# A change to a kernel

A Trainium2 kernel in raw Bass. Each change is traced through the code before it is run; then its result is given, and at the end why.

## The inputs

From the reference program:

~~~python
D_MODEL = 1024
BATCH = 1
SEQ = 512
DEPTH = 1
DEC_BATCH = 8
DEC_SEQ = 4
PAST_LEN = 4096
PAGE_SIZE = 128
W_MIX = 512
N_BRANCH = 4
RG_BLOCKS = 8
RG_BLOCK = W_MIX // RG_BLOCKS
RG_CONV = 4
RG_C = 8.0
CONF_CONV = 31
POOL_WINDOWS = (2, 4, 8, 16)
POOL_GROUPS = len(POOL_WINDOWS)
POOL_GW = W_MIX // POOL_GROUPS
POOL_BUF = max(POOL_WINDOWS) - 1
SC_CONV = 3
D_FF = -(-8 * D_MODEL // (3 * 256)) * 256
IN_COLS = 8 * W_MIX + N_BRANCH * D_MODEL
ALPHA = (2 * DEPTH) ** 0.25
BETA = (8 * DEPTH) ** -0.25
LN_EPS = 1e-5
kernel_name = "hybrid_rglru_conformer_pool_shortconv_decode_step"
~~~

The reference program's inputs, by name, type and shape:

~~~text
x_prompt: float32 [1, 512, 1024]
x_sample: float32 [8, 4, 1024]
state_rglru_h: float32 [1, 8, 512]
state_rglru_conv: float32 [1, 8, 3, 512]
state_conformer_conv: float32 [1, 8, 30, 512]
state_pool: float32 [1, 8, 15, 512]
state_shortconv: float32 [1, 8, 2, 512]
w_in: float32 [1, 1024, 8192]
rg_conv_w: float32 [1, 4, 512]
rg_conv_b: float32 [1, 512]
rg_w_a: float32 [1, 8, 64, 64]
rg_b_a: float32 [1, 512]
rg_w_x: float32 [1, 8, 64, 64]
rg_b_x: float32 [1, 512]
rg_lambda: float32 [1, 512]
cf_conv_w: float32 [1, 31, 512]
cf_conv_b: float32 [1, 512]
cf_ln_g: float32 [1, 512]
cf_ln_b: float32 [1, 512]
pool_w: float32 [1, 4, 128, 128]
pool_scale: float32 [1, 512]
sc_conv_w: float32 [1, 3, 512]
w_branch: float32 [1, 4, 512, 1024]
w_out: float32 [1, 1024, 1024]
ln1_g: float32 [1, 1024]
ln1_b: float32 [1, 1024]
w_ff_gate: float32 [1, 1024, 2816]
w_ff_up: float32 [1, 1024, 2816]
w_ff_down: float32 [1, 2816, 1024]
ln2_g: float32 [1, 1024]
ln2_b: float32 [1, 1024]
~~~

## The kernel

This version passes the check below. Parts that the changes do not touch are left out, as marked.

~~~python
from contextlib import ExitStack
import concourse.bass as bass
from concourse import mybir
F32 = mybir.dt.float32
F32R = mybir.dt.float32r
ALU = mybir.AluOpType
ACT = mybir.ActivationFunctionType
ds = bass.ds
P = 128
D = 1024
W = 512
SEQ = 512
B, T = 8, 4
NT = SEQ + B * T
HALF = NT // 2
FF = 2816
KD, KW, KF = D // P, W // P, FF // P
RING = 4
RG_TAPS, CF_TAPS, SC_TAPS, POOL_BUF = 4, 31, 3, 15
ALPHA = 2.0 ** 0.25
EPS = 1e-5
A_X, A_GATE, B_VAL, B_GATE, C_IN, D_B, D_C, D_H = range(8)
IN_ORDER = (B_VAL, B_GATE, D_C, D_H, D_B, C_IN, A_X, A_GATE)
GATE_COL = 8 * W
BRANCH_ORDER = (3, 2, 0, 1)
U_MIX = KW * 8
U_OUT = U_MIX + 4 * 2 * KD
U_FF = U_OUT + KD
U_DOWN = U_FF + 2 * KF
# ... lines 30 to 33 left out
V_RGB, V_BA, V_BX, V_LAM = V_RGW + 4, V_RGW + 5, V_RGW + 6, V_RGW + 7
V_CFW = V_RGW + 8
V_CFB = V_CFW + CF_TAPS
V_CFG, V_CFLB, V_PSC = V_CFB + 1, V_CFB + 2, V_CFB + 3
# ... lines 38 to 42 left out
        self.eng, self.sem, self.base, self.local = eng, sem, 0, 0
        self.start = 0
    def link(self, ins):
        ins.then_inc(self.sem, 1)
        self.local += 1
        return self.base + self.local
    def after(self, value):
        self.eng.wait_ge(self.sem, value)
    def enter(self, i, per):
        self.start += self.local if isinstance(self.base, int) else 0
        self.base, self.local, self.per = i * per + self.start, 0, per
# ... lines 54 to 56 left out
        self.base, self.local = self.start, 0
    def flush(self):
        self.start += self.local
        self.base, self.local = self.start, 0
def build(nc, i_, o_):
    with ExitStack() as ctx:
        def sem(name):
            return ctx.enter_context(nc.semaphore(name))
        CH = NT * 4
        base = (nc.sbuf_base + 63) // 64 * 64
        top = [base]
# ... lines 68 to 74 stand in the diff
            name_of[0] = name
            return nc.alloc_sbuf_tensor_at(name, shape, dt, offset=offset)
        def new(name, shape, dt):
            n = 4
            for s in shape[1:]:
                n *= s
            name_of[0] = name
            return at(name, shape, dt, take(n))
        x_hi = new("x_hi", [P, KD, NT], F32R)
# ... lines 84 to 87 left out
        at_f = take(KD * CH)
        at_s = take(4 * CH)
# ... lines 90 to 101 stand in the diff
        S = [at(f"scr{j}", [P, NT], F32, at_s + j * CH) for j in range(4)]
        y = [new(f"y{j}", [P, 2 * KW, NT], F32R) for j in range(3)]
        xc = new("xc", [P, KW, NT], F32)
        agate = new("agate", [P, KW, NT], F32)
# ... lines 106 to 124 stand in the diff
        igate = at("igate", [P, KW, NT], F32, at_y + KW * CH)
        h_rows = at("h_rows", [1 + B, W], F32, at_u + 4 * CH)
# ... lines 127 to 134 stand in the diff
        misc_tok = at("misc_tok", [M_ROWS, W], F32, at_i + 4 * D)
        conf_tok = at("conf_tok", [120, 2, W], F32, at_i + 4 * D + 4 * W)
# ... lines 137 to 140 left out
        PAD_A, PAD_B, PAD_C, PAD_D = RG_TAPS - 1, CF_TAPS - 1, POOL_BUF, SC_TAPS - 1
# ... lines 142 to 149 left out
        ax_pad = pad("ax_pad", padded(PAD_A))
        glu_pad = pad("glu_pad", padded(PAD_B))
        cin_pad = pad("cin_pad", padded(PAD_C))
        dch_pad = pad("dch_pad", padded(PAD_D))
        b_val, b_sig, d_b, d_c = (pad(n, NT) for n in ("b_val", "b_sig", "d_b", "d_c"))
        acc = [pad(f"acc{j}", padded(PAD_C)) for j in range(2)]
        main = ctx.enter_context(nc.psum_tensor("main", [P, 4, 512], F32))
        aux = ctx.enter_context(nc.psum_tensor("aux", [P, 4, 512], F32))
        def slot(s):
            return main[:, 2 * s:2 * s + 2, 0:HALF]
        def aslot(s):
            return aux[:, 2 * s:2 * s + 2, 0:HALF]
        def halves(ap):
            return ap.rearrange("p (h n) -> p h n", h=2)
        def steps(ap):
            return ap.rearrange("p (b t) -> p b t", b=B)
        def pr(buf, w, first, n=SEQ):
            return buf[:, first:first + n]
        def sa(buf, w, first, n=T, b0=0, b1=B):
            return steps(buf[:, w + SEQ:w + SEQ + B * (w + T)])[:, b0:b1, first:first + n]
# ... lines 170 to 182 left out
        unit_done = sem("unit_done")
        tile_out = [sem("tile_out0"), sem("tile_out1")]
        glu_made, db_used, cin_used, ax_used = map(
            sem, ("glu_made", "db_used", "cin_used", "ax_used"))
        tails_taken, tails_out, tails_stored = sem("tails_taken"), sem("tails_out"), sem("tails_stored")
# ... lines 188 to 190 left out
        yd_ready = sem("yd_ready")
        side_done, side_out = sem("side_done"), sem("side_out")
        yc_ready, sqrt_ready = sem("yc_ready"), sem("sqrt_ready")
        yc_split = sem("yc_split")
        ya_ready, yb_ready = sem("ya_ready"), sem("yb_ready")
        h_turned, h_copied = sem("h_turned"), sem("h_copied")
        bsq_ready, bvar_ready, bstd_ready, bnorm_ready, bsig_ready = map(
            sem, ("bsq_ready", "bvar_ready", "bstd_ready", "bnorm_ready", "bsig_ready"))
        merged_ready = sem("merged_ready")
        r_ready, rsq_ready, stat_done = sem("r_ready"), sem("rsq_ready"), sem("stat_done")
        var_ready, std_ready = sem("var_ready"), sem("std_ready")
# ... lines 202 to 209 stand in the diff
        w_out = i_["w_out"].rearrange("a (k p) n -> p (a k) n", p=P)
        w_g = i_["w_ff_gate"].rearrange("a (k p) n -> p (a k) n", p=P)
# ... lines 212 to 215 left out
        o_x = o_["y_prompt"].rearrange("a (j p) d -> p (a j) d", p=P)
        o_s = o_["y_sample"].rearrange("b t d -> (b t) d")
        def rows2(ap):
            return ap.rearrange("a b w -> (a b) w")
# ... lines 220 to 223 left out
        def _(sp):
            nc.disable_value_cache = True
            def unit(u, s, src):
                if not (isinstance(u, int) and u < RING):
                    sp.wait_ge(w_lo_ready, u - (RING - 1))
                sp.dma_start(raw[s][:, 0:src.shape[1], :], src).then_inc(raw_landed[s], 16)
# ... lines 230 to 252 left out
            for q, n in enumerate(BRANCH_ORDER):
                with sp.Fori(1, KD // 2 + 1) as i_1:
                    i = i_1 - 1
                    for mm in range(2):
# ... lines 257 to 262 stand in the diff
                    unit(i * RING + (U_OUT + m), m, w_out[:, :, ds(i * (RING * P) + m * P, P)])
            with sp.Fori(1, KF // 2 + 1) as i_1:
                i = i_1 - 1
                for mm in range(2):
# ... lines 267 to 272 stand in the diff
                    k = 0
                    for part, n in enumerate(DOWN_SPLIT):
# ... lines 275 to 291 stand in the diff
        def _(pool):
            pool.memset(ident[:, :], 0.0).then_inc(consts, 1)
            pool.wait_ge(consts, 1)
            pool.affine_select(out=ident[:, :], in_=ident[:, :], compare_op=ALU.not_equal, fill=1.0,
                               base=0, pattern=[[-1, P]], channel_multiplier=1).then_inc(ident_ready, 1)
            pool.memset(sm_raw[:, :, :], 0.0).then_inc(sm_zeroed, 1)
            pool.memset(ones[:, :], 1.0).then_inc(consts, 1)
            pool.memset(glu_pad[:, 0:PAD_B], 0.0).then_inc(glu_made, 1)
            pool.memset(dch_pad[:, 0:PAD_D], 0.0)
# ... lines 301 to 306 stand in the diff
                window = 2 << c
                for j in range(c):
# ... lines 309 to 312 left out
            pool.memset(d_b[:, 0:1], 0.0).then_inc(db_used, 1)
# ... lines 314 to 332 left out
            for k in range(KD):
                pool.wait_ge(x1_hi_ready, k + 1)
                pool.tensor_tensor(x_lo[:, k, :], merged[:, k, :], x_hi[:, k, :].bitcast(F32),
                                   ALU.subtract).then_inc(x1_lo_ready, 1)
            with pool.Fori(0, 2 * KF // RING) as i:
                for u in range(RING):
                    lo(i * RING + (U_FF + u), u, 8)
# ... lines 340 to 345 stand in the diff
            def hi(u, s):
                act.wait_ge(raw_landed[s], (u // RING) * 16 + 16 if isinstance(u, int) else u_quot(u, s))
                act.activation(w_hi[s][:, :, :], raw[s][:, :, :], ACT.Copy).then_inc(w_hi_ready, 1)
# ... lines 349 to 380 left out
            for g in range(2):
                act.wait_ge(turned, KD + 3 + g)
                act.activation(confT[:, 2 * g:2 * g + 2, :],
                               main[:, 2 + g, 0:480].rearrange("p (c n) -> p c n", c=2), ACT.Copy)\
                   .then_inc(conf_ready if g == 0 else tile_out[1], 1)
# ... lines 386 to 388 left out
            for u in range(1, RING):
                hi(u, u)
            act.wait_ge(lam_ready, 1)
# ... lines 392 to 431 stand in the diff
                act.activation(st_p[:, :], aux[0:30, 1, 0:4 * P], ACT.Copy)
                act.activation(st_ax[:, :], aux[0:24, 2, 0:P], ACT.Copy)
                act.activation(st_sc[:, :], aux[0:16, 2, P:2 * P], ACT.Copy).then_inc(tails_out, 1)
                act.wait_ge(tails_out, c + 2)
                cols = ds(c * P, P)
                for dst, r0, r1, src in (
                        ("sample_cf", 0, 120, st_s[:, 0:P]), ("sample_cf", 120, 240, st_s[:, P:2 * P]),
                        ("sample_pool", 0, 120, st_s[:, 2 * P:3 * P]),
                        ("prompt_rgc", 0, 3, st_p[27:30, 0:P]), ("prompt_cf", 0, 30, st_p[:, P:2 * P]),
                        ("prompt_pool", 0, 15, st_p[15:30, 2 * P:3 * P]),
# ... lines 442 to 448 stand in the diff
                hi(u + RING, s)
# ... lines 450 to 466 stand in the diff
                                       scale=miscT[:, c, V_PSC:V_PSC + 1]).then_inc(side_out, 1)
                        act.wait_ge(side_out, c + 1)
                        act.activation(Y_C[:, c, :], pool_t[:, c, :], ACT.Copy).then_inc(yc_ready, 1)
                    for c in range(KW):
                        act.wait_ge(side_done, KW + 2 * c + 1)
# ... lines 472 to 476 left out
                        act.activation(halves(igate[:, c, :]), aslot(1), ACT.Sigmoid,
                                       bias=miscT[:, c, V_BX:V_BX + 1]).then_inc(side_out, 1)
                        act.wait_ge(side_out, KW + 2 * c + 1)
                        own.link(act.activation(th[:, c, :], rgate[:, :], ACT.Tanh,
                                                scale=spv[:, 7, c:c + 1]))
                    act.wait_ge(act_own, KW)
                    act.wait_ge(yc_split, KW)
# ... lines 484 to 497 stand in the diff
                act.activation(S[m % 2][:, :], merged[:, m, :], ACT.Square).then_inc(rsq_ready, 1)
            def layer_norm_tail(j):
                act.wait_ge(var_ready, j + 1)
                act.activation(S[3][:, :], S[3][:, :], ACT.Sqrt).then_inc(std_ready, 1)
                for k in range(KD):
                    act.wait_ge(norm_ready, j * KD + k + 1)
                    act.activation(merged[:, k, :], merged[:, k, :], ACT.Identity,
                                   scale=lnT[:, 16 * j + k:16 * j + k + 1],
                                   bias=lnT[:, 16 * j + 8 + k:16 * j + 9 + k]).then_inc(affine_ready, 1)
                    if j == 0:
                        act.wait_ge(affine_ready, k + 1)
                        act.activation(x_hi[:, k, :], merged[:, k, :], ACT.Copy).then_inc(x1_hi_ready, 1)
# ... lines 510 to 513 left out
            with act.Fori(0, KF // 2) as i:
                for mm in range(2):
                    u = i * 4 + (U_FF + 2 * mm)
                    act.wait_ge(unit_done, u + 1)
                    act.activation(halves(S[mm][:, :]), slot(0), ACT.Silu).then_inc(tile_out[0], 1)
                    hi(u + RING, 2 * mm)
# ... lines 520 to 537 stand in the diff
                n = len(pairs)
                for k, (wh, wl, xh, xl) in enumerate(pairs):
# ... lines 540 to 544 left out
            def unit(u, s, xs, ps_slot, first=True, last=True, n0=0, ready=None):
                pe.wait_ge(w_lo_ready, u + 1)
                n = len(xs)
                for k, (xh, xl) in enumerate(xs):
                    if ready:
                        pe.wait_ge(ready, k + 1)
                    for j, (w, x) in enumerate(((w_lo, xh), (w_hi, xl), (w_hi, xh))):
                        for h in range(2):
                            mm = pe.matmul(slot(ps_slot)[:, h, :], w[s][:, k, :],
                                           x[:, h * HALF:(h + 1) * HALF],
                                           start=(first and k == 0 and j == 0),
                                           stop=(last and k == n - 1 and j == 2))
                mm.then_inc(unit_done, 1)
# ... lines 558 to 593 left out
            pe.wait_ge(misc_ready, 1)
# ... lines 595 to 605 stand in the diff
                                              (dch_pad, PAD_D))):
                    pe.transpose(aux[0:30, 1, j * P:j * P + P], buf[:, w + SEQ - 30:w + SEQ], ident[:, :])
                pe.wait_ge(rows_packed, c + 1)
                for j in range(3):
                    pe.transpose(aux[0:120, 0, j * P:j * P + P], packed[:, 120 * j:120 * j + 120], ident[:, :])
# ... lines 611 to 616 stand in the diff
                if q == 1:
                    pe.wait_ge(sm_lo_ready, 1)
                    for j in range(3 * KW):
                        if j < KW:
                            c, t, src = j, 2 * KW + j, Y_C
                        else:
                            c = (j - KW) // 2
                            t, src = ((j - KW) % 2) * KW + c, Y_A
                        if j >= 2:
# ... lines 626 to 658 stand in the diff
                    for h in range(2):
# ... lines 660 to 671 stand in the diff
            pe.wait_ge(tile_out[0], U_FF // 2 + 1)
            unit(U_FF, 0, x_in, 0, ready=x1_lo_ready)
            pe.wait_ge(tile_out[1], U_FF // 2 + 1)
            unit(U_FF + 1, 1, x_in, 1)
            with pe.Fori(0, KF // 2 - 1) as i:
                for j in range(2):
                    t2_ = i * 2 + (U_FF // 2 + 2 + j)
                    pe.wait_ge(tile_out[0], t2_)
                    unit(i * 4 + (U_FF + 2 + 2 * j), (2 + 2 * j) % RING, x_in, 0)
                    pe.wait_ge(tile_out[1], t2_)
                    unit(i * 4 + (U_FF + 3 + 2 * j), (3 + 2 * j) % RING, x_in, 1)
            pe.wait_ge(tile_out[0], U_DOWN // 2)
# ... lines 684 to 689 stand in the diff
                k = 0
                for part, n in enumerate(DOWN_SPLIT):
                    u = U_DOWN + 3 * m + part
                    if m == 0 and part == 2:
                        pe.wait_ge(hid_lo_ready, KF)
                    unit(u, u % RING, [(h_hi[:, k + j, :], h_lo[:, k + j, :]) for j in range(n)], m % 2,
# ... lines 696 to 718 stand in the diff
            link, after = ch.link, ch.after
# ... lines 720 to 856 left out
            def product(q, i, mm):
                u = i * 4 + (U_MIX + 16 * q + 2 * mm)
                ve.wait_ge(tile_out[0], i * 2 + ((U_MIX + 16 * q) // 2 + mm + 2))
                ve.wait_ge(unit_done, u + 2)
                m = i * 2 + mm
                if q == 0:
                    ve.tensor_tensor(halves(merged[:, m, :]), slot(1), halves(sig[mm][:, :]), ALU.mult)\
                      .then_inc(tile_out[1], 1)
                    return
                ve.tensor_tensor(halves(prod[:, :]), slot(1), halves(sig[mm][:, :]), ALU.mult)\
                  .then_inc(tile_out[1], 1)
                ve.wait_ge(tile_out[1], i * 2 + ((U_MIX + 16 * q) // 2 + mm + 2))
                v = link(ve.tensor_tensor(merged[:, m, :], merged[:, m, :], prod[:, :], ALU.add))
                after(v)
                if q == 3:
                    split(merged[:, m, :], Y_C[:, m, :], Y_A[:, m, :]).then_inc(merged_ready, 1)
            def recurrence(c):
# ... lines 874 to 888 left out
                link(ve.tensor_copy(h_last[:, c, 1:1 + B],
                                    steps(s_x[:, SEQ:NT])[:, :, T - 1:T].rearrange("p b o -> p (b o)")))
# ... lines 891 to 950 stand in the diff
                    after(link(ve.tensor_tensor(merged[:, k, :], merged[:, k, :], S[2][:, :], ALU.subtract)))
# ... lines 952 to 958 stand in the diff
            with ve.Fori(0, KF // 2) as i:
                for mm in range(2):
                    f = i * 2 + mm
                    ve.wait_ge(tile_out[0], i * 2 + (U_FF // 2 + mm + 2))
                    ve.wait_ge(unit_done, i * 4 + (U_FF + 2 * mm + 2))
                    ve.tensor_tensor(halves(S[2 + mm][:, :]), slot(1), halves(S[mm][:, :]), ALU.mult)\
                      .then_inc(tile_out[1], 1)
                    ve.wait_ge(tile_out[1], i * 2 + (U_FF // 2 + mm + 2))
                    ve.wait_ge(hid_hi_ready, f + 1)
# ... lines 968 to 979 stand in the diff
PER_B = 4
# ... lines 981 to 989 left out
def kernel(**inputs):
# ... lines 991 to 994 left out
    arrays, ins, outs = {}, {}, {}
# ... lines 996 to 998 left out
        ins[name] = nc.dram_tensor(f"in_{name}", a.shape, mybir.dt.from_np(a.dtype), kind="ExternalInput").ap()
    for name, shape in _OUTS:
        outs[name] = nc.dram_tensor(f"out_{name}", shape, F32, kind="ExternalOutput").ap()
# ... lines 1002 to 1004 left out
~~~

## The check

Each version is built for the chip and then run in the instruction-level simulator with its race detector on. The run must end, and the outputs must be finite and agree with the reference within bounds. A version can fail by a data race, a semaphore race, a deadlock, NaN or inf, wrong values, a read of memory that it has not written, or a refusal by the build. The simulator fills memory that was never written with NaN and refuses most reads of bytes that still belong to an earlier tile.

## Change 1, to the kernel above

~~~diff
--- before.py
+++ after.py
@@ -68,7 +68,7 @@
         def take(nbytes):
             at = top[0]
             top[0] += (nbytes + 31) // 32 * 32
-            assert top[0] <= nc.sbuf_usable_end, (name_of[0], top[0])
+            assert top[0] <= nc.sbuf_usable_end, (name_of[0], top[0], nc.sbuf_usable_end)
             return at
         name_of = [""]
         def at(name, shape, dt, offset):
@@ -90,12 +90,16 @@
         ident = new("ident", [P, P], F32)
         ones = new("ones", [P, P], F32)
         miscT = new("miscT", [P, KW, M_ROWS], F32)
+        at_v = top[0]
         confT = new("confT", [P, KW, B * 30], F32)
         poolT = new("poolT", [P, KW, B * POOL_BUF], F32)
         lnT = new("lnT", [P, 32], F32)
         inv_count = new("inv_count", [P, KW, POOL_BUF], F32)
         widen = new("widen", [P, KW, 4], F32)
         spv = new("spv", [P, 8, KW], F32)
+        bn = new("bn", [P, SEQ // P + 1, KD, 6], F32)
+        bn_mv = new("bn_mv", [P, SEQ // P + 1, 2], F32)
+        bn_rs = new("bn_rs", [P, SEQ // P + 1, 2], F32)
         h_last = new("h_last", [P, KW, 1 + B], F32)
         at_r = top[0]
         merged = at("merged", [P, KD, NT], F32, at_f)
@@ -106,19 +110,23 @@
         bconv = new("bconv", [P, KW, NT], F32)
         sm_hi = new("sm_hi", [P, 12, P], F32R)
         sm_lo = new("sm_lo", [P, 12, P], F32R)
-        at_st = take(4 * 128 * 10 )
-        at_u = take(6 * CH)
+        at_sig = take(2 * CH)
+        at_u = take(5 * CH)
+        at_st = at_u + 4 * 400
         st_s = at("st_s", [120, 3 * P], F32, at_st)
         st_p = at("st_p", [30, 4 * P], F32, at_st + 4 * 3 * P)
         st_ax = at("st_ax", [24, P], F32, at_st + 4 * 7 * P)
         st_sc = at("st_sc", [16, P], F32, at_st + 4 * 8 * P)
-        sig = [at(f"sig{j}", [P, NT], F32, at_st + j * CH) for j in range(2)]
+        sig = [at(f"sig{j}", [P, NT], F32, at_sig + j * CH) for j in range(2)]
         sq_th = at("sq_th", [P, KW, NT], F32, at_u)
         pool_t = at("pool_t", [P, KW, NT], F32, at_u)
-        bsq = at("bsq", [P, KW, NT], F32, at_u)
+        bsq = at("bsq", [P, KW, NT], F32, at_s)
+        at_sm = at_r + 6 * KW * CH + 3 * KW * CH
+        b_mean, b_std, b_tmp = (at(n, [P, NT], F32, at_sm + j * CH)
+                                for j, n in enumerate(("b_mean", "b_std", "b_tmp")))
         packed = at("packed", [P, 400], F32, at_u)
         rgate = at("rgate", [P, NT], F32, at_u + 4 * CH)
-        prod = at("prod", [P, NT], F32, at_u + 5 * CH)
+        prod = at("prod", [P, NT], F32, at_sm + 3 * CH)
         Y_D, Y_C, Y_A = y
         at_y = at_r
         th = at("th", [P, KW, NT], F32, at_y)
@@ -127,8 +135,13 @@
         h_hi = at("h_hi", [P, KF, NT], F32R, at_r)
         h_lo = at("h_lo", [P, KF, NT], F32R, at_r + KF * CH)
         assert at_r + 2 * KF * CH <= nc.sbuf_usable_end
-        y_tok = at("y_tok", [P, SEQ // P, D], F32, at_r)
-        ys_tok = at("ys_tok", [B * T, D], F32, at_r + SEQ // P * D * 4)
+        NTILE = SEQ // P
+        r_tok = at("r_tok", [P, NTILE, D], F32, at_f)
+        at_t = at_r + 2 * KF * CH
+        rs_tok = at("rs_tok", [B * T, D], F32, at_t)
+        g_row = at("g_row", [P, D], F32, at_t + 4 * D)
+        b_row = at("b_row", [P, D], F32, at_v)
+        assert 4 * D <= 4 * KW * B * (30 + POOL_BUF) and at_t + 8 * D <= nc.sbuf_usable_end
         x_tok = at("x_tok", [P, SEQ // P, D], F32, at_y)
         at_i = at_y + SEQ // P * D * 4
         xs_tok = at("xs_tok", [B * T, D], F32, at_i)
@@ -202,8 +215,10 @@
         norm_ready, affine_ready, x1_hi_ready, x1_lo_ready = map(
             sem, ("norm_ready", "affine_ready", "x1_hi_ready", "x1_lo_ready"))
         hid_hi_ready, hid_lo_ready = map(sem, ("hid_hi_ready", "hid_lo_ready"))
-        y_turned, y_copied = sem("y_turned"), sem("y_copied")
-        ys_turned, ys_copied = sem("ys_turned"), sem("ys_copied")
+        rows_turned, rows_out = sem("rows_turned"), sem("rows_out")
+        row_vecs, bn_zero = sem("row_vecs"), sem("bn_zero")
+        bn_var, bn_std, bn_scale = sem("bn_var"), sem("bn_std"), sem("bn_scale")
+        row_normed, rows_ready, pool_rows = sem("row_normed"), sem("rows_ready"), sem("pool_rows")
         stored = sem("stored")
         w_in = i_["w_in"].rearrange("a (k p) n -> p (a k) n", p=P)
         w_br = i_["w_branch"].rearrange("a b (k p) n -> p (a b k) n", p=P)
@@ -257,6 +272,9 @@
                         u = i * 4 + (U_MIX + 16 * q + 2 * mm)
                         unit(u, 2 * mm, w_in[:, :, ds(i * (2 * P) + (GATE_COL + D * n + P * mm), P)])
                         unit(u + 1, 2 * mm + 1, w_br[:, n * KW:(n + 1) * KW, ds(i * (2 * P) + P * mm, P)])
+            sp.wait_ge(h_copied, 1)
+            sp.dma_start(rows2(o_["prompt_h"]), h_rows[0:1, :]).then_inc(stored, 16)
+            sp.dma_start(rows2(o_["sample_h"]), h_rows[1:1 + B, :]).then_inc(stored, 16)
             with sp.Fori(1, KD // RING + 1) as i_1:
                 i = i_1 - 1
                 for m in range(RING):
@@ -267,6 +285,9 @@
                     u = i * 4 + (U_FF + 2 * mm)
                     unit(u, 2 * mm, w_g[:, :, ds(i * (2 * P) + P * mm, P)])
                     unit(u + 1, 2 * mm + 1, w_u[:, :, ds(i * (2 * P) + P * mm, P)])
+            sp.wait_ge(stored, 2 * 16)
+            for dst, name in ((g_row, "ln2_g"), (b_row, "ln2_b")):
+                sp.dma_start(dst[:, :], i_[name].to_broadcast([P, D])).then_inc(row_vecs, 16)
             with sp.Fori(1, KD // 4 + 1) as i_1:
                 i = i_1 - 1
                 for m in range(4):
@@ -275,17 +296,13 @@
                         j = 3 * m + part
                         unit(i * 12 + (U_DOWN + j), j % RING, w_d[:, k:k + n, ds(i * (4 * P) + m * P, P)])
                         k += n
-            sp.wait_ge(h_copied, 1)
-            sp.dma_start(rows2(o_["prompt_h"]), h_rows[0:1, :]).then_inc(stored, 16)
-            sp.dma_start(rows2(o_["sample_h"]), h_rows[1:1 + B, :]).then_inc(stored, 16)
-            for g in range(2):
-                sp.wait_ge(y_copied, 4 * (g + 1))
-                sp.wait_ge(ys_copied, g + 1)
-                sp.dma_start(o_x[:, :, g * 512:g * 512 + 512], y_tok[:, :, g * 512:g * 512 + 512])\
-                  .then_inc(stored, 16)
-                sp.dma_start(o_s[:, g * 512:g * 512 + 512], ys_tok[:, g * 512:g * 512 + 512])\
-                  .then_inc(stored, 16)
-            sp.wait_ge(stored, 16 * 6)
+            for n, (rdy, cnt, dst, src) in enumerate((
+                    (rows_ready, 1, o_x[:, 0, :], r_tok[:, 0, :]), (rows_ready, 2, o_x[:, 1, :], r_tok[:, 1, :]),
+                    (pool_rows, 2, o_x[:, 3, :], r_tok[:, 3, :]), (rows_ready, 3, o_x[:, 2, :], r_tok[:, 2, :]),
+                    (rows_ready, 4, o_s, rs_tok[:, :]))):
+                sp.wait_ge(rdy, cnt)
+                sp.dma_start(dst, src).then_inc(stored, 16)
+            sp.wait_ge(stored, 16 * 7)
             sp.wait_ge(tails_stored, 1 + 9 * 16 * KW)
             nc.disable_value_cache = False
         @block.gpsimd
@@ -301,6 +318,7 @@
             pool.memset(cin_pad[:, 0:PAD_C], 0.0).then_inc(cin_used, 1)
             pool.memset(ax_pad[:, 0:PAD_A], 0.0).then_inc(ax_used, 1)
             pool.memset(st_s[:, :], 0.0).then_inc(tails_stored, 1)
+            pool.memset(bn_mv[:, :, :], 1.0).then_inc(bn_zero, 1)
             pool.memset(widen[:, :, :], 0.0).then_inc(consts, 1)
             pool.wait_ge(consts, 3)
             for c in range(KW):
@@ -340,6 +358,11 @@
             with pool.Fori(0, KD // 4) as i:
                 for j in range(12):
                     lo(i * 12 + (U_DOWN + j), j % RING, DOWN_SPLIT[j % 3])
+            pool.wait_ge(row_vecs, 32)
+            pool.wait_ge(row_normed, 1)
+            pool.tensor_tensor(r_tok[:, 3, :], r_tok[:, 3, :], g_row[:, :], ALU.mult).then_inc(pool_rows, 1)
+            pool.wait_ge(pool_rows, 1)
+            pool.tensor_tensor(r_tok[:, 3, :], r_tok[:, 3, :], b_row[:, :], ALU.add).then_inc(pool_rows, 1)
         @block.scalar
         def _(act):
             own = Chain(act, act_own)
@@ -392,40 +415,42 @@
             act.activation(spv[:, 1, :], spv[:, 0, :], ACT.Exp).then_inc(z_ready, 1)
             act.wait_ge(sm_landed, 5 * 16)
             act.activation(sm_hi[:, :, :], sm_raw[:, :, :], ACT.Copy).then_inc(sm_hi_ready, 1)
-            with act.Fori(0, KW) as c:
-                for idx, kind in enumerate(IN_ORDER):
-                    u = c * 8 + idx
-                    act.wait_ge(unit_done, u + 1)
-                    ps = slot(idx % 2)
-                    out_sem = tile_out[idx % 2]
-                    if kind == B_VAL:
-                        act.wait_ge(glu_made, c + 1)
-                        act.activation(halves(b_val[:, :]), ps, ACT.Copy).then_inc(out_sem, 1)
-                    elif kind == B_GATE:
-                        act.activation(halves(b_sig[:, :]), ps, ACT.Sigmoid).then_inc(out_sem, 1)
-                    elif kind == D_C:
-                        act.activation(halves(d_c[:, :]), ps, ACT.Copy).then_inc(out_sem, 1)
-                    elif kind == D_B:
-                        act.wait_ge(db_used, c + 1)
-                        act.activation(halves(d_b[:, :]), ps, ACT.Copy).then_inc(out_sem, 1)
-                    elif kind in (C_IN, A_X):
-                        buf, w, used = ((cin_pad, PAD_C, cin_used) if kind == C_IN
-                                        else (ax_pad, PAD_A, ax_used))
-                        act.wait_ge(used, c + 1)
-                        act.wait_ge(tails_taken, c + 1)
-                        a, b = ps[:, 0, :], ps[:, 1, :]
-                        act.activation(buf[:, w:w + HALF], a, ACT.Copy)
-                        act.activation(buf[:, w + HALF:w + SEQ], b[:, 0:SEQ - HALF], ACT.Copy)
-                        act.activation(sa(buf, w, w), steps(b[:, SEQ - HALF:HALF]), ACT.Copy)\
-                           .then_inc(out_sem, 1)
-                    elif kind == A_GATE:
-                        act.activation(halves(agate[:, c, :]), ps, ACT.Copy).then_inc(out_sem, 1)
-                    hi(u + RING, idx % RING)
+            def in_tile(idx, c):
+                kind = IN_ORDER[idx]
+                u = c * 8 + idx
+                act.wait_ge(unit_done, u + 1)
+                ps = slot(idx % 2)
+                out_sem = tile_out[idx % 2]
+                if kind == B_VAL:
+                    act.wait_ge(glu_made, c + 1)
+                    act.activation(halves(b_val[:, :]), ps, ACT.Copy).then_inc(out_sem, 1)
+                elif kind == B_GATE:
+                    act.activation(halves(b_sig[:, :]), ps, ACT.Sigmoid).then_inc(out_sem, 1)
+                elif kind == D_C:
+                    act.activation(halves(d_c[:, :]), ps, ACT.Copy).then_inc(out_sem, 1)
+                elif kind == D_B:
+                    act.wait_ge(db_used, c + 1)
+                    act.activation(halves(d_b[:, :]), ps, ACT.Copy).then_inc(out_sem, 1)
+                elif kind in (C_IN, A_X):
+                    buf, w, used = ((cin_pad, PAD_C, cin_used) if kind == C_IN
+                                    else (ax_pad, PAD_A, ax_used))
+                    act.wait_ge(used, c + 1)
+                    act.wait_ge(tails_taken, c + 1)
+                    a, b = ps[:, 0, :], ps[:, 1, :]
+                    act.activation(buf[:, w:w + HALF], a, ACT.Copy)
+                    act.activation(buf[:, w + HALF:w + SEQ], b[:, 0:SEQ - HALF], ACT.Copy)
+                    act.activation(sa(buf, w, w), steps(b[:, SEQ - HALF:HALF]), ACT.Copy)\
+                       .then_inc(out_sem, 1)
+                elif kind == A_GATE:
+                    act.activation(halves(agate[:, c, :]), ps, ACT.Copy).then_inc(out_sem, 1)
+                hi(u + RING, idx % RING)
+            def pack_tails(c):
                 act.wait_ge(ax_used, c + 2)
                 for (buf, w, n0, n1) in ((glu_pad, PAD_B, 0, 240), (cin_pad, PAD_C, 240, 360),
                                          (ax_pad, PAD_A, 360, 384), (dch_pad, PAD_D, 384, 400)):
                     ins = act.activation(steps(packed[:, n0:n1]), sa(buf, w, T, w), ACT.Copy)
                 ins.then_inc(rows_packed, 1)
+            def store_tails(c):
                 act.wait_ge(tails_taken, c + 2)
                 act.wait_ge(tails_stored, c * (9 * 16) + 1)
                 act.activation(st_s[:, :], aux[0:120, 0, 0:3 * P], ACT.Copy)
@@ -442,7 +467,17 @@
                         ("prompt_sc", 0, 2, st_p[28:30, 3 * P:4 * P]),
                         ("sample_rgc", 0, 24, st_ax[:, :]), ("sample_sc", 0, 16, st_sc[:, :])):
                     act.dma_start(rows3(o_[dst])[r0:r1, cols], src).then_inc(tails_stored, 16)
-            act.wait_ge(tails_stored, 1 + 9 * 16 * KW)
+            for idx in range(2):
+                in_tile(idx, 0)
+            with act.Fori(0, KW - 1) as c:
+                for idx in range(2, 8):
+                    in_tile(idx, c)
+                in_tile(0, c + 1)
+                pack_tails(c)
+                in_tile(1, c + 1)
+                store_tails(c)
+            for idx in range(2, 8):
+                in_tile(idx, KW - 1)
             def gate(u, s, mm):
                 act.wait_ge(unit_done, u + 1)
                 act.activation(halves(sig[mm][:, :]), slot(0), ACT.Sigmoid).then_inc(tile_out[0], 1)
@@ -450,17 +485,28 @@
             def used(u, s):
                 act.wait_ge(unit_done, u + 1)
                 hi(u + RING, s)
+            def pairs(q, i, tails=False):
+                u = i * 4 + (U_MIX + 16 * q)
+                gate(u, 0, 0)
+                if tails:
+                    pack_tails(KW - 1)
+                used(u + 1, 1)
+                if tails:
+                    store_tails(KW - 1)
+                if q == 2:
+                    act.wait_ge(bnorm_ready, i + 1)
+                    act.activation(S[3][:, :], S[2][:, :], ACT.Sigmoid).then_inc(bsig_ready, 1)
+                gate(u + 2, 2, 1)
+                used(u + 3, 3)
             for q in range(4):
-                with act.Fori(0, KD // 2) as i:
-                    u = i * 4 + (U_MIX + 16 * q)
-                    gate(u, 0, 0)
-                    used(u + 1, 1)
-                    if q == 2:
-                        act.wait_ge(bnorm_ready, i + 1)
-                        act.activation(S[3][:, :], S[2][:, :], ACT.Sigmoid).then_inc(bsig_ready, 1)
-                    gate(u + 2, 2, 1)
-                    used(u + 3, 3)
                 if q == 0:
+                    pairs(0, 0, tails=True)
+                with act.Fori(1 if q == 0 else 0, KD // 2) as i:
+                    pairs(q, i)
+                if q == 0:
+                    act.wait_ge(tails_stored, 1 + 9 * 16 * KW)
+                    act.wait_ge(tile_out[1], (U_MIX + 16) // 2 + 1)
+                    act.activation(bsq[:, :, :], bconv[:, :, :], ACT.Square).then_inc(bsq_ready, 1)
                     for c in range(KW):
                         act.wait_ge(side_done, c + 1)
                         act.activation(halves(pool_t[:, c, :]), aslot(c % 2), ACT.Copy,
@@ -484,14 +530,12 @@
                     act.activation(sq_th[:, :, :], th[:, :, :], ACT.Sqrt, bias=1e-30)
                     act.activation(agate[:, :, :], agate[:, :, :], ACT.Gelu_apprx_tanh)\
                        .then_inc(sqrt_ready, 1)
-                if q == 1:
-                    act.wait_ge(ya_ready, KW)
-                    act.activation(bsq[:, :, :], bconv[:, :, :], ACT.Square).then_inc(bsq_ready, 1)
+                    act.wait_ge(bvar_ready, 1)
+                    act.activation(b_std[:, :], b_std[:, :], ACT.Sqrt).then_inc(bstd_ready, 1)
+                if q == 2:
                     act.wait_ge(h_turned, 1)
                     act.activation(h_rows[:, :], aux[0:1 + B, 0, :], ACT.Copy).then_inc(h_copied, 1)
-                    act.wait_ge(bvar_ready, 1)
-                    act.activation(S[1][:, :], S[1][:, :], ACT.Sqrt).then_inc(bstd_ready, 1)
-            def residual_squares(m, n0):
+            def residual_squares(m, n0=0):
                 act.wait_ge(r_ready, n0 + m + 1)
                 if n0 + m >= 2:
                     act.wait_ge(stat_done, n0 + m - 1)
@@ -520,18 +564,28 @@
                     used(u + 1, 2 * mm + 1)
                     act.wait_ge(tile_out[1], i * 2 + (U_FF // 2 + mm + 2))
                     act.activation(h_hi[:, i * 2 + mm, :], S[2 + mm][:, :], ACT.Copy).then_inc(hid_hi_ready, 1)
+            def rows(m):
+                act.wait_ge(rows_turned, m + 1)
+                act.activation(r_tok[:, :, m * P:m * P + P],
+                               aux[:, m % 2, :].rearrange("p (j n) -> p j n", j=NTILE), ACT.Copy)
+                act.activation(rs_tok[:, m * P:m * P + P], aux[0:B * T, 2 + m % 2, 0:P], ACT.Copy)\
+                   .then_inc(rows_out, 1)
             for m in range(KD):
                 for part in range(3):
                     u = U_DOWN + 3 * m + part
                     if u + RING < U_END:
                         used(u, u % RING)
-                residual_squares(m, KD)
-            layer_norm_tail(1)
-            for k in range(KD):
-                act.wait_ge(y_turned, k + 1)
-                act.activation(y_tok[:, :, k * P:k * P + P],
-                               main[:, k % 4, :].rearrange("p (j n) -> p j n", j=4), ACT.Copy)\
-                   .then_inc(y_copied, 1)
+                if m >= 1:
+                    rows(m - 1)
+            rows(KD - 1)
+            act.wait_ge(bn_var, 1)
+            act.activation(bn_rs[:, :, 0:1], bn_mv[:, :, 1:2], ACT.Sqrt, bias=EPS).then_inc(bn_std, 1)
+            act.wait_ge(bn_scale, 1)
+            for j in (3, 0, 1, 2, 4):
+                n = P if j < NTILE else B * T
+                t = r_tok[:, j, :] if j < NTILE else rs_tok[:, :]
+                act.activation(t, t, ACT.Identity, scale=bn_rs[0:n, j, 0:1], bias=bn_rs[0:n, j, 1:2])\
+                   .then_inc(row_normed, 1)
         @block.tensor
         def _(pe):
             def passes(ps, pairs, last):
@@ -595,11 +649,10 @@
             pe.wait_ge(tails_out, 1)
             pe.transpose(aux[:, 1, 0:P], ident[:, :], ident[:, :]).then_inc(tails_taken, 1)
             x_in = [(x_hi[:, k, :], x_lo[:, k, :]) for k in range(KD)]
-            with pe.Fori(0, KW) as c:
-                for idx in range(8):
-                    u = c * 8 + idx
-                    pe.wait_ge(tile_out[idx % 2], c * 4 + (idx // 2 + 1))
-                    unit(u, idx % RING, x_in, idx % 2)
+            def in_tile(idx, c):
+                pe.wait_ge(tile_out[idx % 2], c * 4 + (idx // 2 + 1))
+                unit(c * 8 + idx, idx % RING, x_in, idx % 2)
+            def turn_tails(c):
                 pe.wait_ge(ax_used, c + 2)
                 pe.wait_ge(tails_out, c + 1)
                 for j, (buf, w) in enumerate(((ax_pad, PAD_A), (glu_pad, PAD_B), (cin_pad, PAD_C),
@@ -611,6 +664,27 @@
                 pe.transpose(aux[0:24, 2, 0:P], packed[:, 360:384], ident[:, :])
                 pe.transpose(aux[0:16, 2, P:2 * P], packed[:, 384:400], ident[:, :])\
                   .then_inc(tails_taken, 1)
+            for idx in range(2):
+                in_tile(idx, 0)
+            with pe.Fori(0, KW - 1) as c:
+                for idx in range(2, 8):
+                    in_tile(idx, c)
+                for idx in range(2):
+                    in_tile(idx, c + 1)
+                turn_tails(c)
+            for idx in range(2, 8):
+                in_tile(idx, KW - 1)
+            def pairs(q, i, xs, branch_ready, tails=False):
+                for mm_ in range(2):
+                    u = i * 4 + (U_MIX + 16 * q + 2 * mm_)
+                    t2_ = i * 2 + ((U_MIX + 16 * q) // 2 + mm_ + 1)
+                    pe.wait_ge(tile_out[0], t2_)
+                    unit(u, 2 * mm_, x_in, 0)
+                    if tails and mm_ == 0:
+                        turn_tails(KW - 1)
+                    pe.wait_ge(tile_out[1], t2_)
+                    pe.wait_ge(branch_ready, KW)
+                    unit(u + 1, 2 * mm_ + 1, xs, 1)
             for q in range(4):
                 yq = (Y_D, Y_C, Y_A, Y_D)[q]
                 xs = [(yq[:, k, :], yq[:, KW + k, :]) for k in range(KW)]
@@ -626,33 +700,24 @@
                             pe.wait_ge(side_out, j - 1)
                         passes(aslot(j % 2), [(sm_hi[:, t, :], sm_lo[:, t, :], src[:, c, :],
                                                src[:, KW + c, :])], True).then_inc(side_done, 1)
-                    pe.wait_ge(yc_split, KW)
-                if q == 2:
-                    pe.wait_ge(ya_ready, KW)
-                    for c in range(KW):
-                        mm = pe.transpose(aux[0:1 + B, 0, c * P:c * P + P], h_last[:, c, :], ident[:, :])
-                    mm.then_inc(h_turned, 1)
                     pe.wait_ge(bsq_ready, 1)
-                    pe.wait_ge(h_copied, 1)
                     for s, src in ((0, bconv), (1, bsq)):
+                        pe.wait_ge(side_out, 3 * KW - 1 + s)
                         for c in range(KW):
                             for h in range(2):
                                 mm = pe.matmul(aslot(s)[:, h, :], ones[:, :],
                                                src[:, c, h * HALF:(h + 1) * HALF],
                                                start=(c == 0), stop=(c == KW - 1))
                         mm.then_inc(side_done, 1)
+                if q == 3:
+                    for c in range(KW):
+                        mm = pe.transpose(aux[0:1 + B, 0, c * P:c * P + P], h_last[:, c, :], ident[:, :])
+                    mm.then_inc(h_turned, 1)
+                branch_ready = (yd_ready, yc_split, ya_ready, yb_ready)[q]
                 if q == 0:
-                    pe.wait_ge(yd_ready, KW)
-                if q == 3:
-                    pe.wait_ge(yb_ready, KW)
-                with pe.Fori(0, KD // 2) as i:
-                    for mm_ in range(2):
-                        u = i * 4 + (U_MIX + 16 * q + 2 * mm_)
-                        t2_ = i * 2 + ((U_MIX + 16 * q) // 2 + mm_ + 1)
-                        pe.wait_ge(tile_out[0], t2_)
-                        unit(u, 2 * mm_, x_in, 0)
-                        pe.wait_ge(tile_out[1], t2_)
-                        unit(u + 1, 2 * mm_ + 1, xs, 1)
+                    pairs(0, 0, xs, branch_ready, tails=True)
+                with pe.Fori(1 if q == 0 else 0, KD // 2) as i:
+                    pairs(q, i, xs, branch_ready)
             def sums(m, n0):
                 pe.wait_ge(rsq_ready, n0 + m + 1)
                 for s, src in ((0, merged[:, m, :]), (1, S[m % 2][:, :])):
@@ -660,12 +725,11 @@
                         mm = pe.matmul(aslot(s)[:, h, :], ones[:, :], src[:, h * HALF:(h + 1) * HALF],
                                        start=(m == 0), stop=(m == KD - 1))
                 mm.then_inc(stat_done, 1)
-            pe.wait_ge(merged_ready, KD)
             xs = [(Y_C[:, k, :], Y_A[:, k, :]) for k in range(KD)]
             for m in range(KD):
                 u = U_OUT + m
                 pe.wait_ge(tile_out[m % 2], u // 2 + 1)
-                unit(u, u % RING, xs, m % 2)
+                unit(u, u % RING, xs, m % 2, ready=merged_ready if m == 0 else None)
                 if m >= 1:
                     sums(m - 1, 0)
             sums(KD - 1, 0)
@@ -684,6 +748,14 @@
             unit(U_DOWN - 2, 2, x_in, 0)
             pe.wait_ge(tile_out[1], U_DOWN // 2)
             unit(U_DOWN - 1, 3, x_in, 1)
+            def turn_rows(m):
+                pe.wait_ge(r_ready, KD + m + 1)
+                if m >= 2:
+                    pe.wait_ge(rows_out, m - 1)
+                r = S[m % 2]
+                for j in range(NTILE):
+                    pe.transpose(aux[:, m % 2, j * P:j * P + P], r[:, j * P:j * P + P], ident[:, :])
+                pe.transpose(aux[0:B * T, 2 + m % 2, 0:P], r[:, SEQ:NT], ident[:, :]).then_inc(rows_turned, 1)
             pe.wait_ge(hid_lo_ready, KF - 1)
             for m in range(KD):
                 pe.wait_ge(tile_out[m % 2], U_DOWN // 2 + m // 2 + 1)
@@ -696,23 +768,8 @@
                          first=(part == 0), last=(part == 2))
                     k += n
                 if m >= 1:
-                    sums(m - 1, KD)
-            sums(KD - 1, KD)
-            for k in range(KD):
-                pe.wait_ge(affine_ready, KD + k + 1)
-                if k == 0:
-                    pe.wait_ge(tile_out[0], U_DOWN // 2 + KD // 2 + 1)
-                    pe.wait_ge(tile_out[1], U_DOWN // 2 + KD // 2 + 1)
-                if k >= 4:
-                    pe.wait_ge(y_copied, k - 3)
-                for j in range(SEQ // P):
-                    mm = pe.transpose(main[:, k % 4, j * P:j * P + P], merged[:, k, j * P:j * P + P],
-                                      ident[:, :])
-                mm.then_inc(y_turned, 1)
-                mm = pe.transpose(aux[0:32, k // 4, (k % 4) * P:(k % 4) * P + P], merged[:, k, SEQ:NT],
-                                  ident[:, :])
-                if k % 4 == 3:
-                    mm.then_inc(ys_turned, 1)
+                    turn_rows(m - 1)
+            turn_rows(KD - 1)
         @block.vector
         def _(ve):
             ch = Chain(ve, dve)
@@ -891,60 +948,56 @@
                 after(link(ve.tensor_tensor(s_b[:, :], s_x[:, :], agate[:, c, :], ALU.mult)))
                 split(s_b[:, :], Y_A[:, c, :], Y_A[:, c + KW, :]).then_inc(ya_ready, 1)
                 ve.wait_ge(ya_ready, c + 1)
-            def statistics(n, mean, var, sem_out):
+            def statistics(n, mean, var, prod2, sem_out):
                 link(ve.tensor_scalar(halves(mean[:, :]), aslot(0), 1.0 / n, None, ALU.mult))
                 after(ch.base + ch.local)
                 after(link(ve.tensor_tensor(prod2[:, :], mean[:, :], mean[:, :], ALU.mult)))
                 after(link(ve.scalar_tensor_tensor(halves(var[:, :]), aslot(1), 1.0 / n, halves(prod2[:, :]),
                                                    ALU.mult, ALU.subtract)))
                 ve.tensor_scalar(var[:, :], var[:, :], 0.0, EPS, ALU.max, ALU.add).then_inc(sem_out, 1)
-            prod2 = S[3]
             for q in range(4):
+                if q == 0:
+                    ve.wait_ge(tails_taken, KW + 1)
                 if q == 1:
                     for c in range(KW):
                         ve.wait_ge(yc_ready, c + 1)
                         ve.tensor_tensor(Y_C[:, c + KW, :], pool_t[:, c, :], Y_C[:, c, :].bitcast(F32),
                                          ALU.subtract).then_inc(yc_split, 1)
+                    ve.wait_ge(side_done, 3 * KW + 2)
+                    statistics(W, b_mean, b_std, b_tmp, bvar_ready)
                 if q == 2:
-                    ve.wait_ge(side_done, 3 * KW + 2)
-                    statistics(W, S[0], S[1], bvar_ready)
                     ve.wait_ge(bstd_ready, 1)
-                    after(link(ve.reciprocal(S[1][:, :], S[1][:, :])))
+                    after(link(ve.reciprocal(b_std[:, :], b_std[:, :])))
                 ch.flush()
                 with ve.Fori(0, KD // 2) as i:
                     ch.enter(i, (0, 2 + PER_REC, 2 + PER_B, 4)[q])
                     if q == 2:
                         t = bconv[:, i, :]
-                        after(link(ve.tensor_tensor(t, t, S[0][:, :], ALU.subtract)))
-                        after(link(ve.tensor_tensor(t, t, S[1][:, :], ALU.mult)))
+                        after(link(ve.tensor_tensor(t, t, b_mean[:, :], ALU.subtract)))
+                        after(link(ve.tensor_tensor(t, t, b_std[:, :], ALU.mult)))
                         ve.tensor_scalar(S[2][:, :], t, vec(i, V_CFG), vec(i, V_CFLB), ALU.mult, ALU.add)\
                           .then_inc(bnorm_ready, 1)
                     product(q, i, 0)
-                    product(q, i, 1)
                     if q == 1:
                         ve.wait_ge(sqrt_ready, 1)
                         recurrence(i)
+                    product(q, i, 1)
                     if q == 2:
                         ve.wait_ge(bsig_ready, i + 1)
                         after(link(ve.tensor_tensor(bconv[:, i, :], S[2][:, :], S[3][:, :], ALU.mult)))
                         split(bconv[:, i, :], Y_D[:, i, :], Y_D[:, i + KW, :]).then_inc(yb_ready, 1)
                 ch.leave(KD // 2)
-            def residual(m, u_done, t_val, n0):
+            def residual(m, u_done, t_val, n0, out):
                 ve.wait_ge(unit_done, u_done)
                 ve.scalar_tensor_tensor(halves(S[2][:, :]), halves(x_lo[:, m, :].bitcast(F32)), ALPHA,
                                         slot(m % 2), ALU.mult, ALU.add).then_inc(tile_out[m % 2], 1)
                 ve.wait_ge(tile_out[m % 2], t_val)
-                ve.scalar_tensor_tensor(merged[:, m, :], x_hi[:, m, :].bitcast(F32), ALPHA, S[2][:, :],
+                ve.scalar_tensor_tensor(out, x_hi[:, m, :].bitcast(F32), ALPHA, S[2][:, :],
                                         ALU.mult, ALU.add).then_inc(r_ready, 1)
                 ve.wait_ge(r_ready, n0 + m + 1)
             def layer_norm(j):
                 ve.wait_ge(stat_done, KD * (j + 1))
-                link(ve.tensor_scalar(halves(S[2][:, :]), aslot(0), 1.0 / D, None, ALU.mult))
-                after(ch.base + ch.local)
-                after(link(ve.tensor_tensor(S[1][:, :], S[2][:, :], S[2][:, :], ALU.mult)))
-                after(link(ve.scalar_tensor_tensor(halves(S[3][:, :]), aslot(1), 1.0 / D, halves(S[1][:, :]),
-                                                   ALU.mult, ALU.subtract)))
-                ve.tensor_scalar(S[3][:, :], S[3][:, :], 0.0, EPS, ALU.max, ALU.add).then_inc(var_ready, 1)
+                statistics(D, S[2], S[3], S[1], var_ready)
                 ve.wait_ge(std_ready, j + 1)
                 after(link(ve.reciprocal(S[3][:, :], S[3][:, :])))
                 for k in range(KD):
@@ -952,7 +1005,7 @@
                     ve.tensor_tensor(merged[:, k, :], merged[:, k, :], S[3][:, :], ALU.mult)\
                       .then_inc(norm_ready, 1)
             for m in range(KD):
-                residual(m, U_OUT + m + 1, (U_OUT + m) // 2 + 2, 0)
+                residual(m, U_OUT + m + 1, (U_OUT + m) // 2 + 2, 0, merged[:, m, :])
             layer_norm(0)
             ve.wait_ge(norm_ready, KD)
             ch.flush()
@@ -968,12 +1021,36 @@
                     ve.tensor_tensor(h_lo[:, f, :], S[2 + mm][:, :], h_hi[:, f, :].bitcast(F32), ALU.subtract)\
                       .then_inc(hid_lo_ready, 1)
                     ve.wait_ge(hid_lo_ready, f + 1)
+            def row_statistics(m):
+                ve.wait_ge(rows_out, m + 1)
+                for j in range(NTILE):
+                    link(ve.bn_stats(bn[:, j, m, :], r_tok[:, j, m * P:m * P + P]))
+                link(ve.bn_stats(bn[0:B * T, NTILE, m, :], rs_tok[:, m * P:m * P + P]))
             for m in range(KD):
-                residual(m, U_DOWN + 3 * m + 3, U_DOWN // 2 + m // 2 + 2, KD)
-            layer_norm(1)
-            for g in range(2):
-                ve.wait_ge(ys_turned, g + 1)
-                ve.tensor_copy(ys_tok[:, g * 512:g * 512 + 512], aux[0:32, g, :]).then_inc(ys_copied, 1)
+                if m >= 2:
+                    ve.wait_ge(rows_turned, m - 1)
+                residual(m, U_DOWN + 3 * m + 3, U_DOWN // 2 + m // 2 + 2, KD, S[m % 2][:, :])
+                if m >= 1:
+                    row_statistics(m - 1)
+            row_statistics(KD - 1)
+            after(ch.base + ch.local)
+            ve.wait_ge(bn_zero, 1)
+            for j in range(NTILE):
+                ins = ve.bn_aggr(bn_mv[:, j, :], bn[:, j, :, :].rearrange("p k s -> p (k s)"))
+                link(ins)
+            ve.bn_aggr(bn_mv[0:B * T, NTILE, :], bn[0:B * T, NTILE, :, :].rearrange("p k s -> p (k s)"))\
+              .then_inc(bn_var, 1)
+            ve.wait_ge(bn_std, 1)
+            after(link(ve.reciprocal(bn_rs[:, :, 0:1], bn_rs[:, :, 0:1])))
+            ve.scalar_tensor_tensor(bn_rs[:, :, 1:2], bn_mv[:, :, 0:1], -1.0, bn_rs[:, :, 0:1],
+                                    ALU.mult, ALU.mult).then_inc(bn_scale, 1)
+            ve.wait_ge(row_vecs, 32)
+            for n, j in enumerate((0, 1, 2, 4)):
+                q = P if j < NTILE else B * T
+                t = r_tok[:, j, :] if j < NTILE else rs_tok[:, :]
+                ve.wait_ge(row_normed, n + 2)
+                after(link(ve.tensor_tensor(t, t, g_row[0:q, :], ALU.mult)))
+                ve.tensor_tensor(t, t, b_row[0:q, :], ALU.add).then_inc(rows_ready, 1)
 N_SMALL = 21
 PER_IN = 98
 PER_REC = 14
~~~

### Trace

1. Hunks in order.
- Assert text only.
- SBUF layout: `at_v`, `bn`, `bn_mv`, `bn_rs`; `sig` gets its own 2*CH; the `st_*` tiles move to `at_u + 1600`; `at_u` shrinks to 5*CH; `bsq` moves onto S; `b_mean/b_std/b_tmp/prod` move onto `at_sm`.
- `r_tok`, `rs_tok`, `g_row`, `b_row` replace `y_tok/ys_tok`; ten new semaphores replace four.
- SP: the h stores move earlier, two broadcast loads are added, five row stores end the kernel.
- Pool: a memset of `bn_mv`, and scale/shift of row tile 3.
- ACT: rotated input loop, `pack_tails/store_tails`, `pairs`, earlier `bsq`, row copies and normalisation.
- PE: the same rotation, side sums moved to q=1, h transposes moved to q=3, `turn_rows`.
- DVE: statistics in q=1, `recurrence` between the two products, `bn_stats/bn_aggr`.

2. Bytes relative to `at_r`. CH = 544*4 = 2176. y takes 24 CH and xc, agate, bconv 12 CH, so `at_sm = at_r + 36*CH` = 78336, which is the address of `sm_hi`. sm_hi+sm_lo end at 90624, sig ends at 94976, at_u spans 94976..105856. The two old blocks were 5120+13056 = 18176 and become 15232. The bn tiles add 960+64+64 = 1088. Net use falls by 1856. `at_t` = 44*2176 = 95744 = at_u+768; rs_tok ends at 99840, g_row at 103936, below 105856. `b_row` needs 4096 of the 5760 bytes of confT+poolT. No space refusal.

3. Overlays inside at_u. packed is 0..1600, st 1600..6208, rgate and h_rows start at 8704. `pool_t` and `sq_th` (0..8704) cover st, and ACT waits `tails_stored, 1 + 9 * 16 * KW` before writing pool_t. g_row covers at_u+4864..8960, 256 bytes of h_rows; SP's `sp.wait_ge(stored, 2 * 16)` precedes that load. Closed.

4. Does `bsq` on S collide? It is written after `tile_out[1]` reaches (32+16)//2+1 = 25: one initial, 16 input tiles, 8 q=0 products. The last q=0 product on DVE has therefore finished. PE reads bsq after `bsq_ready`; DVE's next printed S use is in q=1 after `side_done, 3 * KW + 2` = 14, and 12 passes plus 2 sums make 14. Closed for the printed S users.

5. `b_mean`..`prod` run over sm_hi/sm_lo (8704 of 12288 bytes). The last readers are the 12 PE passes; DVE writes only after side_done 14, and `prod` is first written in the q=1 loop after that. Closed. The PE sums need side_out 11 then 12, the evacuations of j=10 and j=11, so the aux banks are free.

6. Is there a cycle at q=1? DVE waits side_done 14; PE needs side_out 12 and bsq_ready from ACT; ACT reaches those without new DVE work. ACT then waits `yc_split`, which DVE issues before waiting for 14, and `bvar_ready` after. The q=1 units wait `yc_split` and the gates. No cycle.

7. Rotated input loop, c=0. PE runs idx 2..7 of c=0, idx 0 and 1 of c=1, then turn_tails(0). ACT runs the same tiles with pack_tails(0) between idx 0 and 1, then store_tails(0). PE waits rows_packed 1, made after tile 0 of c=1, whose unit PE has already issued. ACT waits tails_taken 2 after that. Middle trip c=1: rows_packed 2, tails_taken 3. Last trip c=2: idx 0,1 of c=3. Tail 3 goes through pairs(0,0): unit, gate, pack, turn_tails, unit u+1, used, store. PE's turn_tails(3) needs rows_packed 4, given before `used` waits for u+2. No cycle.

8. Are pads overwritten early? cin_pad and ax_pad wait `tails_taken, c + 1`. The dch_pad product needs d_c, made after store_tails and so after tails_taken. glu_pad differs: b_val and b_sig of c+1 exist before turn_tails(c) is guaranteed done, and PE reads glu_pad directly. A DVE wait on tails_taken before the GLU write could order this, and that code is left out. The C_IN/A_X wait was already redundant with the old store_tails, so the passing code carried such waits explicitly; the DVE one cannot be confirmed. Open.

9. merged (at_f) is written in q=0 after `ve.wait_ge(tails_taken, KW + 1)`. That follows PE's pad reads and, through rows_packed, ACT's. packed is rewritten only after store_tails has waited for tails_taken. aux banks: store_tails(3) precedes the second gate, which later PE units need before the side passes. Closed.

10. h path: ya_ready is waited in q=2 pairs, so the q=3 transposes read a finished h_last. aux bank 0 was last read by statistics, before the recurrences. ACT copies to h_rows before the q=3 gates. The first `sums` needs rsq_ready, later on ACT. Closed.

11. U_OUT m=0 waits `merged_ready` k+1 per k, 1..8; the splits increment in order. Slot 0 was freed by the gate. Closed.

12. Down loop. m=0: DVE writes S[0]. m=1: S[1], then row_statistics(0). m=2: waits rows_turned 1, then rewrites S[0]. PE's turn_rows(m) waits r_ready 8+m+1 and, for m>=2, rows_out m-1, the copy of m-2 from the same banks. m=7: rows_out 6, S[1] free at rows_turned 6. ACT does `used` for m, then rows(m-1), while PE issues the units of m, then turn_rows(m-1); unit u+4 weights come from `used(u)`. No cycle. PE and ACT use alternate aux banks where they may overlap, as the Trainium skill's PSUM page advises, since two engines in a shared bank and quadrant at the same time collide.

13. r_tok is 16384 bytes in the 17408 of merged; merged's last readers are Pool's x1_lo subtractions, which PE waited for in U_FF. Closed.

14. Statistics: 40 linked bn_stats, then `after(ch.base + ch.local)`. For j=4 only 32 partitions are aggregated, but the Pool memset of 1.0 fills the rest and DVE waits bn_zero, so Sqrt on [P,5,1] sees no NaN. bn itself is read only where written. `bn_rs` becomes 1/std and -mean/std, and ACT's Identity takes both as [P,1] pointers, which the Trainium skill's ScalarE page allows. The Sqrt bias EPS is an immediate, like the 1e-30 used elsewhere, also legal by that page.

15. Tail order: ACT normalises 3,0,1,2,4, row_normed 1..5. Pool waits 1 for tile 3; DVE waits 2,3,4,5 for 0,1,2,4. Pool's second op waits pool_rows 1. Stores match: rows_ready 1,2, pool_rows 2, rows_ready 3,4; stored 7*16. Each of row_vecs and stored is waited for at its full total, never at a partial count.

16. Chain counts: moving `recurrence` between products keeps 2+PER_REC links per trip; the q=1 statistics links precede `ch.flush()`. Correct.

17. Weighing: no printed fault is certain. The riskiest printed access is bsq on S, closed by the wait for tile_out[1] = 25 and side_done 14. The glu_pad rewrite in step 8 is the one possible data race, and it rests on left-out code. A pass is forecast.

Verdict before the run: it passes the check (chance of passing: 70 in 100).

### Result

The version passed the check.

## Why change 1 passed

A near version read memory that it had not written, or went out of bounds:

~~~text
RuntimeError: Attempt to read data for sbuf tensor h_rows_106 (id: 63) accessed memory that's potentially conflicting with
  - g_row_111 (line 76, 
~~~

From that version to this one:

~~~diff
--- before.py
+++ after.py
@@ -273,4 +273,7 @@
                         unit(u, 2 * mm, w_in[:, :, ds(i * (2 * P) + (GATE_COL + D * n + P * mm), P)])
                         unit(u + 1, 2 * mm + 1, w_br[:, n * KW:(n + 1) * KW, ds(i * (2 * P) + P * mm, P)])
+            sp.wait_ge(h_copied, 1)
+            sp.dma_start(rows2(o_["prompt_h"]), h_rows[0:1, :]).then_inc(stored, 16)
+            sp.dma_start(rows2(o_["sample_h"]), h_rows[1:1 + B, :]).then_inc(stored, 16)
             with sp.Fori(1, KD // RING + 1) as i_1:
                 i = i_1 - 1
@@ -283,4 +286,5 @@
                     unit(u, 2 * mm, w_g[:, :, ds(i * (2 * P) + P * mm, P)])
                     unit(u + 1, 2 * mm + 1, w_u[:, :, ds(i * (2 * P) + P * mm, P)])
+            sp.wait_ge(stored, 2 * 16)
             for dst, name in ((g_row, "ln2_g"), (b_row, "ln2_b")):
                 sp.dma_start(dst[:, :], i_[name].to_broadcast([P, D])).then_inc(row_vecs, 16)
@@ -293,7 +297,4 @@
                         unit(i * 12 + (U_DOWN + j), j % RING, w_d[:, k:k + n, ds(i * (4 * P) + m * P, P)])
                         k += n
-            sp.wait_ge(h_copied, 1)
-            sp.dma_start(rows2(o_["prompt_h"]), h_rows[0:1, :]).then_inc(stored, 16)
-            sp.dma_start(rows2(o_["sample_h"]), h_rows[1:1 + B, :]).then_inc(stored, 16)
             for n, (rdy, cnt, dst, src) in enumerate((
                     (rows_ready, 1, o_x[:, 0, :], r_tok[:, 0, :]), (rows_ready, 2, o_x[:, 1, :], r_tok[:, 1, :]),
~~~

The easiest place to break is `h_rows`, which shares bytes with the new `g_row`. By the printed layout `g_row` covers `at_u` + 4864 to 8960 and `h_rows` starts at `at_u` + 4*CH = 8704, so 256 bytes coincide.

The near version issued the `prompt_h` and `sample_h` stores after the whole down-projection loop, but loaded `g_row` before it. Its message names exactly that pair: a read of `h_rows_106` meeting `g_row_111`.

This version sends both stores after the mixing loop, behind `sp.wait_ge(h_copied, 1)`, and puts `sp.wait_ge(stored, 2 * 16)` in front of the two broadcast loads. Only those two DMAs have raised `stored` by then, so 32 means that both have finished reading. The message shows that the owner of the bytes has changed, and the Trainium skill's DMA page gives the cure: make the issuing engine wait for the first DMA's full completion count before it issues the dependent one; a place on the same queue is not a substitute. Moving the stores alone, without that wait, was not run.

`h_copied` is raised by ACT after the q=2 pairs, once PE has made `h_turned` ahead of the q=3 units, so the early wait on SP closes no cycle.

On a chip. No chip run of this version is shown, and a pass in the simulator leaves that open.

The trace in hindsight. The forecast was right. Step 3 decided it: it found the 256 shared bytes and the wait on `stored` that separates them, which is the pair in the near version's message.

Step 15 is false in "Each of row_vecs and stored is waited for at its full total, never at a partial count": `stored` is also waited for at 2*16 = 32, while its final total is 16*7 = 112. The 32 is safe because only two DMAs that raise `stored` had been issued by then.

Step 4 is inexact in placing DVE's next printed use of `S` in q=1: by name it is `S[2]` in the q=2 loop, which comes later still, so the step's conclusion stands; where the `s_x` and `s_b` of `recurrence` lie is in left-out lines.

The `glu_pad` doubt of step 8 is settled for this run in the simulator: no race was reported; the ordering line is left out. Step 9 on the pads lying under `merged`, and step 16 on the link count of `recurrence`, rested on left-out lines.

To carry over. When a change places a new DMA destination over an older buffer, work out the overlap in bytes and check that the older buffer's last DMA read is waited for by its full semaphore count before the new load is issued.
